# A change to a kernel

A Trainium2 kernel in raw Bass. Each change is traced through the code before it is run; then its result is given, and at the end why.

## The inputs

From the reference program:

~~~python
D_MODEL = 1024
BATCH = 1
SEQ = 512
DEPTH = 4
CTX_LEN = 256
GRID_W = 64
N_MIXERS = 3
WIDTH = D_MODEL
POOL_WINDOWS = (2, 4, 8, 16)
N_POOL_GROUPS = 4
POOL_GROUP = WIDTH // N_POOL_GROUPS
HEAD_DIM = 64
N_HEADS = WIDTH // HEAD_DIM
WIN_ROWS_MAX = 8
WIN_COLS = 16
CONV_WIDTH = 3
EPS = 1e-6
N_POOL_LAYERS = (DEPTH + 2) // 3
N_NA_LAYERS = (DEPTH + 1) // 3
N_CONV_LAYERS = DEPTH // 3
DEPTH_2 = 2
AXIS_DIM = HEAD_DIM // 2
ATTN_WIDTH = D_MODEL // 2
N_Q_HEADS = ATTN_WIDTH // HEAD_DIM
N_KV_HEADS = N_Q_HEADS // 4
KV_WIDTH = N_KV_HEADS * HEAD_DIM
FOURIER_WIDTH = D_MODEL // 4
FOURIER_GROUP = 64
N_FOURIER_GROUPS = FOURIER_WIDTH // FOURIER_GROUP
GMLP_WIDTH = D_MODEL // 4
GMLP_HEAD = 64
N_GMLP_HEADS = GMLP_WIDTH // GMLP_HEAD
CHUNK = 128
Q_BLOCK = 128
MIX_WIDTH = ATTN_WIDTH + FOURIER_WIDTH + GMLP_WIDTH
IN_WIDTH = ATTN_WIDTH + 2 * KV_WIDTH + FOURIER_WIDTH + 2 * GMLP_WIDTH
D_FF = 4 * D_MODEL
ROPE_THETA = 10000.0
_drawn_inputs = setup_inputs
def setup_inputs(seed=0):
    out = dict(first_inputs(seed))
    for name, value in second_inputs(seed + 1).items():
        if name != "x":
            out[name + "_2"] = value
    return out
def setup_inputs(seed=0):
    import zlib
    import numpy as np
    out = dict(_drawn_inputs(seed))
    spreads = {}
    factors = {'ctx': 2.821,
     'norm_g': 4.098,
     'ada_b': 3.607,
     'na_rpb': 8.0,
     'conv_db': 8.0,
     'final_g': 2.781,
     'ctx_2': 5.621,
     'norm1_g_2': 8.0,
     'norm2_g_2': 4.55,
     'q_norm_g_2': 8.0,
     'k_norm_g_2': 8.0,
     'gmlp_v_g_2': 8.0,
     'b_spatial_2': 8.0}
    for name, (base, spread) in spreads.items():
        noise = np.random.default_rng([zlib.crc32(name.encode()), seed]).standard_normal(out[name].shape)
        drawn = base * np.exp(spread * noise) if base else spread * noise
        out[name] = __import__('jax').numpy.asarray(drawn.astype(out[name].dtype))
    for name, factor in factors.items():
        out[name] = (out[name] * factor).astype(out[name].dtype)
    return out
~~~

## The kernel

This version passes the check below. Parts that the changes do not touch are left out, as marked.

~~~python
from contextlib import ExitStack
import numpy as np
from concourse import mybir
P = 128
D = 1024
KT = D // P
TX, TC = 512, 256
TT = TX + TC
NT = TT // P
EPS = 1e-6
F32 = mybir.dt.float32
F32R = mybir.dt.float32r
# ... lines 13 to 15 left out
GRID_W, ROWS, WIN = 64, 8, 16
NDR = 2 * 8 - 1
NDC = 2 * WIN - 1
NHEADS_NA = 16
PADL = 8
UX, UC = 0, TX + 2 * PADL
UW = TX + TC + 4 * PADL
# ... lines 23 to 26 left out
NA_BIAS_W = 5 * P
N_SECT = 24
DMA_SCRATCH = 2048
GELU_C = 0.7978845608028654
GELU_A = 0.044715
SECT0 = [0, 3, 6, 9, 12, 18]
ON_DVE = 6
CTX_SECT = {0, 1, 2, 3, 4} | set(range(12, 18)) | {18, 19}
class Step:
    def __init__(self, kind, T=None, m=None, src=None, ev=None, part=None, pair=None, grp=None, layer=None, sect=None,
                 nxT=0, k=None, g=None, c=None, x0=None, what=None, half=None, qt=None, st=None, eb=None, nk=None,
                 first=False, na=False, col=None, tile=None, q0=None, n0=None, nn=None, in_end=None, has_turn=False, late=False,
                 after=()):
        self.kind, self.T, self.m, self.src, self.ev, self.part, self.pair = kind, T, m, src, ev, part, pair
        self.grp, self.layer, self.sect, self.nxT, self.k, self.g, self.c = grp, layer, sect, nxT, k, g, c
        self.x0, self.what, self.half, self.qt, self.st, self.eb, self.nk = x0, what, half, qt, st, eb, nk
        self.first, self.na, self.col, self.tile, self.q0, self.n0, self.nn = first, na, col, tile, q0, n0, nn
        self.in_end, self.has_turn, self.after, self.late = in_end, has_turn, list(after), late
        self.turn, self.w, self.ada = None, None, []
        self.pt, self.reader, self.scores, self.trans, self.of, self.in_turn = 0, self, None, None, None, False
# ... lines 47 to 53 stand in the diff
        return None
    if s.kind in ("gtrans", "four1") or (s.kind == "unit" and s.ev in ACT_ONLY):
        return "act"
    return "dve"
def plan():
    steps = []
    ada_queue = [(s, k) for s in range(N_SECT) for k in range(KT)]
    results = []
    def add(kind, **a):
        s = Step(kind, **a)
        s.i = len(steps)
        steps.append(s)
        return s
    owed = [0]
    def with_ada(s, n=1):
        owed[0] += n
        for _ in range(min(2, owed[0]) if n else 0):
            if ada_queue:
                s.ada.append(ada_queue.pop(0))
                owed[0] -= 1
                if s.ada[-1] == (SECT0[4] - 1, KT - 1):
                    s.swap = True
                    break
    def half_unit(src, ev, T, part, m=0, **a):
        return add("unit" if part else "upart", src=src, ev=ev, T=T, m=m, part=part, has_turn=True, **a)
    def full(src, ev, T, m=0, after=(), chunks=1, **a):
        s = add("unit", src=src, ev=ev, T=T, m=m, part=None, has_turn=True, **a)
        s.after = list(after)
        if ev == "xupd" and m == KT - 1:
# ... lines 83 to 88 stand in the diff
        add("sq0", k=k, T=TT, x0=0)
# ... lines 90 to 100 stand in the diff
            add("cond_rows", k=0).after = [red]
        back = add("back", T=T)
        if g == 0:
            add("gain", g=g, T=T, sect=sect)
# ... lines 105 to 120 stand in the diff
                add("sq0", k=m, T=TC, x0=TX)
        y = []
        for half in range(2):
            for mm in range(4):
                m = half * 4 + mm
# ... lines 126 to 142 stand in the diff
        sc[n] = add("scores", na=True, pair=n // 8, half=n % 8 // 4, qt=n % 4, st=0, eb=n % 2, n0=n, nk=len(NA_CHUNKS[n % 4]))
        sc[n].after = [q, k]
    def na_trans(n):
        tr[n] = add("trans", na=True, eb=n % 2, col=n % 2 * P, nk=len(NA_CHUNKS[n % 4]), qt=n % 4)
# ... lines 147 to 149 left out
        soft[n] = add("soft", na=True)
        soft[n].scores, soft[n].trans = sc.get(n + 1), tr.get(n)
# ... lines 152 to 156 left out
        mm.after = [soft[n + 1], vt]
# ... lines 158 to 165 left out
    vt.after = [made["v"]]
    for n in range(n_steps):
# ... lines 168 to 170 left out
        if n + 1 < n_steps:
            src = cur if i == 7 else made
# ... lines 173 to 185 left out
        if i == 0 and t:
            vt = add("vtrans")
            vt.after = [made["v"]]
        if i == 7:
# ... lines 190 to 210 stand in the diff
        back.reader.back = back
    for L in range(2):
# ... lines 213 to 219 stand in the diff
            hn = add("hnorm", T=t, what=kind, m=m, layer=L, st=0)
            hn.after = [u]
            back = add("back", T=t)
            if kind == "sgv":
# ... lines 224 to 228 left out
        units = [("sk", 0, TT)] + [("sq", m, T) for m in range(4)] + [("v", 0, TT)]
        units += [("sf", 0, T), ("sf", 1, T), ("su", 0, T), ("su", 1, T), ("sgv", 0, T), ("sgv", 1, T)]
        hn_of = {}
        for j, (e, m, t) in enumerate(units):
# ... lines 233 to 241 stand in the diff
                if todo is not None:
                    hn_of[todo.what, todo.m] = head_steps(todo)
                if e == "sf" and m == 0:
                    vt = add("vtrans")
# ... lines 246 to 256 left out
        def four1():
            if four:
                m, n0 = four.pop(0)
# ... lines 260 to 262 left out
        hn.after = [last_in]
# ... lines 264 to 271 left out
        back = add("back", T=T)
        four1()
        back.reader = hn_of["sgv", 1] = add("gnorm", T=T, m=1, layer=L)
        back.reader.back = back
# ... lines 276 to 293 left out
        sc, tr, pv_of, soft = {}, {}, {}, {}
# ... lines 295 to 334 left out
            if values is not None:
                s_pv_out(values, tr[n])
        for n in (len(todo) - 2, len(todo) - 1) if both else (len(todo) - 4, len(todo) - 2):
            mm = s_pv(n)
# ... lines 339 to 353 stand in the diff
    for s in steps:
        if s.kind == "upart":
            s.turn, s.w = turn, w
        elif s.kind == "unit":
            if s.ev == "poolmix":
# ... lines 359 to 364 stand in the diff
            s.turn = turn
            turn += 1
        elif s.has_turn:
            s.turn = turn
            turn += 1
        elif s.idle:
            s.idle = turn
        elif s.in_turn:
            s.turn = turn
        elif s.of is not None:
# ... lines 375 to 381 stand in the diff
    a = d = 0
    for s in steps:
        s.a0, s.d0 = a, d
        a += ends_in(s) == "act"
        d += ends_in(s) == "dve"
        s.a1, s.d1 = a, d
    return steps, w, results
def build_blocks(nc, A, out):
    steps, n_units, results = plan()
    with ExitStack() as ctx:
        at = [DMA_SCRATCH + 128]
# ... lines 393 to 398 left out
        Xx = sb("x_lat", [P, KT, TX])
        xc_at = at[0]
        Xc = sb("x_ctx", [P, KT, TC])
        BIAS = [sb(f"bias{n}", [P, NA_BIAS_W], F32, xc_at + n * NA_BIAS_W * 4) for n in range(3)]
# ... lines 403 to 409 left out
        T = []
# ... lines 411 to 414 left out
        T1, T2, T3, T4 = T
        IDN, ONES, BONES, PERM = (sb(n, [P, P]) for n in ("ident", "ones", "head_ones", "rope_swap"))
        CS = sb("dft64", [P, 2 * P])
        MOD = sb("modulation", [P, N_SECT, 2, KT])
# ... lines 419 to 425 left out
        GA = sb("gain_cols", [P, 2, KT])
        ST = sb("softmax_stats", [P, 2, 8])
        EPSC, SQT = sb("eps", [P, 1]), sb("sqrt_tmp", [P, 1])
        RMS = sb("rms", [P, 2 * NT])
# ... lines 430 to 456 left out
        EX = [T4, T2]
# ... lines 458 to 461 left out
        PS = ctx.enter_context(nc.psum_tensor("turns", [P, 2, 1024], F32))
        SP_ = ctx.enter_context(nc.psum_tensor("scores", [P, 2, 1024], F32))
        def sem(name):
            return ctx.enter_context(nc.semaphore(name))
        raw_landed = [sem(f"raw_landed{n}") for n in range(2)]
        w_rounded, w_split = sem("w_rounded"), sem("w_split")
        ada_landed = [sem(f"ada_landed{n}") for n in range(2)]
        ada_done = sem("ada_done")
        crow_in, crow_tanh, crow_made = sem("cond_rows_in"), sem("cond_rows_tanh"), sem("cond_rows_made")
        cond_in = sem("cond_in")
        adx_in = [sem(f"ada_first_in{n}") for n in range(2 * KT)]
        turn_mm = sem("turn_mm")
        score_mm = [sem(f"score_mm{n}") for n in range(2)]
        act_done, dve_done = sem("act_done"), sem("dve_done")
        for_dve, for_act = sem("piece_for_dve"), sem("piece_for_act")
        act_own, dve_own = sem("act_own"), sem("dve_own")
# ... lines 478 to 483 stand in the diff
            if s.kind == "unit":
                turn_of_w[s.w] = s.turn
        step_of_turn = {s.turn: s for s in steps if s.has_turn and s.kind != "upart"}
# ... lines 487 to 492 stand in the diff
        first_ctx2 = [s for s in by_kind["sq0"] if s.x0 == TX][0]
        na_norm_end = [s for s in by_kind["ntile"] if s.g == 1][-1]
        four_first = [s for s in by_kind["four1"] if s.m == 0 and s.n0 == 0]
        sk_steps = [s for s in by_kind["unit"] if s.ev == "sk"]
        def segs(t):
            return [(0, TX)] if t == TX else [(0, TX), (TX, TC)]
# ... lines 499 to 503 left out
            return ap.rearrange("p (r b c) -> p b r c", b=4, r=ROWS, c=WIN)[:, q0 // P:q0 // P + 2]
        def paired(ap):
            return ap.rearrange("p (b r c) -> p b r c", b=2, r=ROWS, c=WIN)
# ... lines 507 to 514 stand in the diff
            sp.dma_start(CV[:], A["cond"]).then_inc(cond_in, 16)
            sp.dma_start(Xx[:], A["xT"].rearrange("(k p) t -> p k t", p=P)).then_inc(x_in, 16)
            sp.dma_start(Xc[:], A["ctxT"].rearrange("(k p) t -> p k t", p=P)).then_inc(x_in, 16)
            for dst, src in ((ONES, "ones"), (IDN, "ident"), (BONES, "bones"), (PERM, "perm"), (CS, "dft64"), (ADAB, "adab"),
                             (NG, "normg"), (PSC, "psc"), (CW, "cw"), (HG, "hg"), (EDGE, "edge")):
                sp.dma_start(dst[:], A[src]).then_inc(consts_in, 16)
            for n in range(2 * KT):
                sp.dma_start(ADX[n], A["adapack"][n % 2 * KT + n // 2]).then_inc(adx_in[n], 16)
            for c in range(2):
                sp.dma_start(CROW[:, c, :], A["crow"][c:c + 1, :].broadcast_to((P, D))).then_inc(crow_in, 16)
            for w in range(4):
                if w >= 2:
                    sp.wait_ge(w_split, w - 1)
                sp.dma_start(RAW[:, w % 2, :], A["wpack"][w]).then_inc(raw_landed[w % 2], 16)
            chunk = 2 * KT
            for s in steps:
                for _ in s.ada:
                    if chunk >= 2 * KT + 2:
                        sp.wait_ge(ada_done, chunk - 1 - 2 * KT)
                    sp.dma_start(ADR[:, chunk % 2, :], A["adapack"][chunk]).then_inc(ada_landed[chunk % 2], 16)
                    chunk += 1
                if s.swap:
                    sp.wait_ge(ada_done, chunk - 2 * KT)
                    for c in range(2):
                        sp.dma_start(CROW[:, c, :], A["crow"][2 + c:3 + c, :].broadcast_to((P, D))).then_inc(crow_in, 16)
                if s.kind == "unit" and turn_of_w[s.w] == s.turn and s.w + 4 < n_units:
                    w = s.w + 4
                    sp.wait_ge(w_split, w - 1)
                    sp.dma_start(RAW[:, w % 2, :], A["wpack"][w]).then_inc(raw_landed[w % 2], 16)
                if s is na_norm_end:
                    sp.wait_ge(dve_done, s.d1)
                    for n in range(2):
                        sp.dma_start(BIAS[n][:], A["bias"][n]).then_inc(bias_in[n], 16)
                if s.kind == "scores" and s.na and s.n0 + 2 < len(na_scores):
                    n = s.n0 + 2
                    if n >= 3:
                        sp.wait_ge(dve_done, na_scores[n - 3].reader.d1)
                    sp.dma_start(BIAS[n % 3][:], A["bias"][n]).then_inc(bias_in[n % 3], 16)
                if s is first_ctx2:
                    sp.wait_ge(dve_done, na_pv_end.d1)
# ... lines 555 to 561 stand in the diff
                    sp.dma_start(BS[:], A["bsp"][L]).then_inc(sp_in, 16)
                if s in four_first:
                    sp.wait_ge(turn_mm, s.in_end.turn + 1)
                    sp.dma_start(DC[:], A["dft_cos"]).then_inc(dft_in, 16)
                    sp.dma_start(DS[:], A["dft_sin"]).then_inc(dft_in, 16)
            for m, s in enumerate(results):
                sp.wait_ge(dve_done, s.d1)
                sp.dma_start(out[m * P:m * P + P, :], Xx[:, m, :]).then_inc(out_done, 16)
            sp.wait_ge(out_done, 16 * KT)
        @block.gpsimd
        def _(pool):
            for s in steps:
                if s in n_scaled:
                    x = s.scores
                    pool.wait_ge(dve_done, s.d1)
# ... lines 577 to 581 left out
        def _(pe):
            def wait_steps(after):
                a = max([x.a1 for x in after if ends_in(x) == "act"], default=0)
                d = max([x.d1 for x in after if ends_in(x) == "dve"], default=0)
                if a:
                    pe.wait_ge(act_done, a)
                if d:
                    pe.wait_ge(dve_done, d)
            def free_turn(s):
                if s.turn >= 2:
                    wait_steps([step_of_turn[s.turn - 2].reader])
            last_scores = [None, None]
            def free_scores(b, s):
                if last_scores[b] is not None:
                    wait_steps([last_scores[b].reader])
                last_scores[b] = s
            def keep_warm(n, turn=None):
                if turn is not None:
                    wait_steps([step_of_turn[turn - 2].reader])
                    dst = PS[:, turn % 2, 0:256]
                else:
                    if last_scores[1] is not None:
                        wait_steps([last_scores[1].reader])
                    dst = SP_[:, 1, 0:256]
# ... lines 606 to 631 stand in the diff
                    keep_warm(3)
                for x in (s, v) if v else (s,):
                    if x.part != 1:
                        pe.wait_ge(w_split, x.w + 1)
# ... lines 636 to 638 left out
                ks = list(range(KT))
                if s.part is not None:
                    ks = ks[s.part * 4:s.part * 4 + 4]
                if s.ev == "poolmix":
                    ks = [0, 1]
                if s.late:
                    ks = ks[4:] + ks[:4]
                lag = 2 if v else 0
                for j in range(len(ks) + lag):
                    if j < len(ks):
                        tile(s, ks[j], j == 0, j == len(ks) - 1)
                    if v and j >= lag:
# ... lines 651 to 656 stand in the diff
                    pe.wait_ge(consts_in, 16 * 11)
                    pe.wait_ge(dve_done, 1)
                    free_turn(s)
# ... lines 660 to 667 left out
                    ins.then_inc(turn_mm, 1)
                elif s.kind == "adared":
                    free_turn(s)
                    wait_steps(s.after)
                    for c in range(1 + (s.sect in CTX_SECT)):
                        for j in range(KT):
                            ins = pe.matmul(PS[:, b, c * KT + j:c * KT + j + 1], ACCS[c][:, j * P:j * P + P], ONES[:, 0:1],
# ... lines 675 to 694 stand in the diff
                    wait_steps(s.after)
                    free_scores(0, s)
                    for n in range(s.T // P):
                        ins = pe.matmul(SP_[:, 0, 2 * n:2 * n + 2], T2[:, n * P:n * P + P], BONES[:, 0:P:64], start=True, stop=True)
                    ins.then_inc(score_mm[0], 1)
                elif s.kind == "rope":
                    free_scores(1, s)
                    pe.matmul(SP_[:, 1, 0:TX], PERM[:], T1[:, 0:TX], start=True, stop=True).then_inc(score_mm[1], 1)
                elif s.kind == "vtrans":
# ... lines 704 to 707 left out
                    ins.then_inc(score_mm[1], 1)
                elif s.kind == "scores":
# ... lines 710 to 713 left out
                    if s.both:
# ... lines 715 to 718 left out
                        ins.then_inc(score_mm[s.st], 1)
# ... lines 720 to 724 left out
                    for n, (x, y) in enumerate(((qh, kh), (qh, kl), (ql, kh))):
                        if s.na:
                            _, at_l, at_c = score_at(s.qt)
# ... lines 728 to 734 left out
                elif s.kind == "trans":
                    if s.na:
                        wait_steps(s.after)
                        free_scores(1, s)
                        dst = SP_[:, 1, :]
                    else:
# ... lines 741 to 743 left out
                        dst = PS[:, b, :]
# ... lines 745 to 812 left out
        def _(act):
            given, taken, own = [0], [0], [0]
            def give(ins):
                given[0] += 1
                ins.then_inc(for_dve, 1)
            def take():
                taken[0] += 1
                act.wait_ge(for_act, taken[0])
            def chain(ins):
                own[0] += 1
                ins.then_inc(act_own, 1)
                act.wait_ge(act_own, own[0])
            def done(ins):
                ins.then_inc(act_done, 1)
            def load_table(f):
                chain(act.activation(SQT[:], EPSC[:], f))
            def scores_in(b, s):
                act.wait_ge(score_mm[b], s.fill)
            def round_unit(w):
                if w < n_units:
                    act.wait_ge(raw_landed[w % 2], 16 * (w // 2 + 1))
                    if w >= 3:
                        act.wait_ge(turn_mm, turn_of_w[w - 3] + 1)
                    act.activation(Wh[:, w % 3, :], RAW[:, w % 2, :], ACT.Copy).then_inc(w_rounded, 1)
            prev = None
            for s in steps + [None]:
# ... lines 839 to 843 left out
                if prev is not None and prev.kind == "ntile" and prev.g == 0 and prev.k == KT - 1:
                    round_unit(2)
                if prev is not None and (prev.kind == "cond_rows" or prev.swap):
                    n = 2 if prev.swap else 1
                    act.wait_ge(crow_in, 32 * n)
                    if prev.swap:
                        act.wait_ge(ada_done, KT * (SECT0[4] - 2))
                    else:
                        act.wait_ge(turn_mm, prev.after[0].turn + 1)
                    for c in range(2):
                        if c:
                            act.wait_ge(crow_made, 2 * n - 1)
                        act.activation(ACC[:], CROW[:, c, :], ACT.Tanh, scale=0.5).then_inc(crow_tanh, 1)
# ... lines 857 to 867 stand in the diff
                    act.wait_ge(act_done, s.a0)
# ... lines 869 to 875 stand in the diff
                    give(act.activation(CVT[:], CV[:], ACT.Tanh, scale=0.5))
                elif s.kind == "sq0":
                    if s.k == 0 and s.x0 == 0:
                        act.wait_ge(x_in, 32)
# ... lines 880 to 893 stand in the diff
                elif s.kind == "final":
                    take()
                    give(act.activation((T1, T2)[s.k % 2][:, 0:t], Xx[:, s.k, :], ACT.Square))
# ... lines 897 to 902 left out
                elif s.kind == "rope":
# ... lines 904 to 906 left out
                    if s.what == "sk":
                        dst = SKh[:, 0:t]
                    else:
                        dst = SQh[:, s.m, 0:t]
# ... lines 911 to 914 left out
                elif s.kind == "soft":
                    x = s.trans
                    if x is not None:
                        if s.na:
                            scores_in(1, x)
                            src = SP_[:, 1, 0:x.nk * P]
                        else:
                            act.wait_ge(turn_mm, x.turn + 1)
                            src = PS[:, x.turn % 2, 0:x.nk * P * (1 + x.both)]
# ... lines 924 to 927 left out
                    if x is not None:
                        st, ex, nk = ST[:, x.eb, :], EX[x.eb], x.nk * P
# ... lines 930 to 934 left out
                        else:
                            for j in range(1 + x.both):
                                part = slice(j * nk, j * nk + nk)
# ... lines 938 to 959 left out
                else:
# ... lines 961 to 970 left out
                    elif s.ev in ("gate", "cgate"):
                        give(act.activation(T1[:, 0:t], ps[:, 0:t], ACT.Tanh, scale=0.5))
                        if s.ev == "cgate":
                            take()
                            give(act.activation(Oh[:, m, :], T2[:, 0:t], ACT.Copy))
# ... lines 976 to 986 stand in the diff
                            act.activation(dst[:, TX:TT], ps[:, TX:TT], ACT.Copy)
                            give(act.activation(by_cols(dst[:, 0:TX]), by_rows(ps[:, 0:TX]), ACT.Copy))
                        else:
# ... lines 990 to 1012 left out
        def _(dve):
            taken, own = [0], [0]
            chunk = [0]
            def give(ins):
                ins.then_inc(for_act, 1)
            def take():
                taken[0] += 1
                dve.wait_ge(for_dve, taken[0])
            def chain(ins):
                own[0] += 1
                ins.then_inc(dve_own, 1)
                dve.wait_ge(dve_own, own[0])
            def done(ins):
                ins.then_inc(dve_done, 1)
            def scores_in(b, s):
                dve.wait_ge(score_mm[b], s.fill)
            def tt(dst, x, y, op):
                return dve.tensor_tensor(dst, x, y, op)
            def stt(dst, x, c, y, op0, op1):
                return dve.scalar_tensor_tensor(out=dst, in0=x, scalar=c, in1=y, op0=op0, op1=op1)
            def ada_chunk(sect, k):
# ... lines 1034 to 1037 left out
                both = sect in CTX_SECT
# ... lines 1039 to 1044 left out
            def cond_rows(n):
                for c in range(2):
                    dve.wait_ge(crow_tanh, 2 * n - 1 + c)
                    stt(CROW[:, c, :], ACC[:], 1.0, CROW[:, c, :], ALU.add, ALU.mult).then_inc(crow_made, 1)
# ... lines 1049 to 1057 stand in the diff
                        ins = dve.tensor_copy(T4[:, lo:lo + sz], sq[:, lo:lo + sz])
                    else:
                        ins = tt(T4[:, lo:lo + sz], T4[:, lo:lo + sz], sq[:, lo:lo + sz], ALU.add)
                return ins
            def window_means(s):
                w = WINDOWS[s.m // 2]
                chain(tt(T1[:, 1:UW], U[:, 0:UW - 1], U[:, 1:UW], ALU.add))
                cur, lo, hi, width = T1, 1, UW, 2
                while width < w:
                    d = width // 2
                    nxt = T2 if cur is T1 else T1
                    lo, hi = lo + d, hi - d
                    chain(tt(nxt[:, lo:hi], cur[:, lo - d:hi - d], cur[:, lo + d:hi + d], ALU.add))
                    cur, width = nxt, width * 2
                parts = [(PADL, 0, TX)] + ([(UC + PADL, TX, TC)] if s.T == TT else [])
# ... lines 1073 to 1094 left out
            for s in steps:
                b = None if s.turn is None else s.turn % 2
                ps = None if b is None else PS[:, b, :]
# ... lines 1098 to 1148 left out
                        split_unit(1)
                elif s.kind == "sq0":
                    take()
# ... lines 1152 to 1161 stand in the diff
                        normed(s, 0)
                    if s.k < KT - 1:
# ... lines 1164 to 1170 stand in the diff
                elif s.kind == "final":
                    if s.k == 0:
                        scores_in(0, s.back)
                    for k in ([0, 1] if s.k == 0 else [s.k + 1] if s.k < KT - 1 else []):
# ... lines 1175 to 1190 left out
                elif s.kind == "rope":
# ... lines 1192 to 1204 left out
                    hi, lo = (SKh[:, 0:t], SKl[:, 0:t]) if s.what == "sk" else (SQh[:, s.m, 0:t], SQl[:, s.m, 0:t])
# ... lines 1206 to 1210 left out
                elif s.kind == "soft":
                    x = s.scores
                    if x is not None:
                        st, ex, nk = ST[:, x.eb, :], EX[x.eb], x.nk * P
                        scores_in(x.st, x)
                        if s.na:
                            dve.wait_ge(bias_in[x.n0 % 3], 16 * (x.n0 // 3 + 1))
                            s0 = score_at(x.qt)[0]
                            bias = BIAS[x.n0 % 3][:, 0:nk]
# ... lines 1220 to 1272 left out
                elif s.kind == "unit":
# ... lines 1274 to 1284 left out
                        take()
                        done(rest(Ol[:, m, :], T2[:, 0:t], Oh[:, m, :]))
                    elif s.ev == "poolmix":
                        give(stt(T2[:, 0:t], ps[:, 0:t], PSC[:, s.layer, m:m + 1], G[:, m, 0:t], ALU.mult, ALU.mult))
# ... lines 1289 to 1300 stand in the diff
                        hi, lo = (Qh, Ql) if s.ev == "q" else (Kh, Kl)
                        p = s.pair % 2
                        if s.ev == "k":
                            rest(lo[:, p, TX:TT], ps[:, TX:TT], hi[:, p, TX:TT])
# ... lines 1305 to 1330 left out
                if s.kind == "ntile" and s.g == 0 and s.k == KT - 1:
# ... lines 1332 to 1365 left out
    tok = np.arange(TX)
# ... lines 1367 to 1376 left out
    at = np.full((4, ROWS, WIN, NA_BIAS_W), NDR * NDC + 1)
# ... lines 1378 to 1414 left out
        for part in (0, 1, 3, 2):
# ... lines 1416 to 1420 left out
        for part in (1, 2, 0, 3):
# ... lines 1422 to 1425 left out
    for L in range(2):
# ... lines 1427 to 1447 left out
    bias = [i["ada_b"][L][s * D:s * D + D] for L in range(4) for s in range(3)]
# ... lines 1449 to 1475 left out
~~~

## The check

Each version is built for the chip and then run in the instruction-level simulator with its race detector on. The run must end, and the outputs must be finite and agree with the reference within bounds. A version can fail by a data race, a semaphore race, a deadlock, NaN or inf, wrong values, a read of memory that it has not written, or a refusal by the build. The simulator fills memory that was never written with NaN and refuses most reads of bytes that still belong to an earlier tile.

## Change 1, to the kernel above

~~~diff
--- before.py
+++ after.py
@@ -47,7 +47,15 @@
         self.partner, self.joined, self.back, self.fill = None, False, None, 0
         self.idle = 0
         self.swap = False
+        self.tok, self.twin, self.split, self.inline, self.inside = None, None, None, False, {}
         self.both = False
+def parts_of(s):
+    if s.tok is not None:
+        return [(int(s.tok[0] >= TX), *s.tok)]
+    return [(0, 0, TX)] if s.T == TX else [(0, 0, TX), (1, TX, TC)]
+HALVES = {TX: ((0, TC), (TC, TC)), TT: ((0, TX), (TX, TC))}
+def scale_at(lo):
+    return TX if lo == TC else lo
 ACT_ONLY, DVE_ONLY = {"u", "v", "cg", "sk", "sq", "sf"}, {"cv", "cb"}
 def ends_in(s):
     if s.kind in ("upart", "scores", "trans", "pvmm", "back", "cond_rows"):
@@ -83,6 +91,8 @@
             owed[0] += 1
             chunks = 0
         with_ada(s, chunks)
+        if ev == "xupd" and a["nxT"]:
+            add("xsum", T=T, m=m)
         return s
     add("silu_c")
     for k in range(KT):
@@ -90,11 +100,60 @@
     first = add("adafirst")
     add("adape", sect=0, has_turn=True)
     del ada_queue[:2 * KT]
+    def updated_norm(src, T, after, sect_u, g, sect, late=False):
+        for m in range(KT - 3):
+            full(src, "xupd", T, m, after=after if m == 0 else (), sect=sect_u, nxT=T, late=late and m == 0)
+        at = {}
+        def part(m, tok):
+            at[m, tok] = s = add("unit", src=src, ev="xupd", T=T, m=m, sect=sect_u, nxT=T, has_turn=True)
+            s.tok, s.twin = tok, at.get((m, a))
+            if tok is a:
+                s.twin = None
+                if m < KT - 1:
+                    with_ada(s)
+                else:
+                    owed[0] += 1
+            at[m, tok, "sum"] = x = add("xsum", T=T, m=m)
+            x.tok = tok
+        def stat(tok):
+            s = add("nstat", T=T, g=g, sect=sect)
+            s.tok, s.after = tok, [at[KT - 1, tok, "sum"]]
+            return s
+        def spread(tok, st):
+            s = add("back", T=T)
+            s.tok, s.after = tok, [st]
+            return s
+        def tiles_of(tok, back, ks):
+            for k in ks:
+                tiles[tok].append(add("ntile", T=T, k=k, g=g, sect=sect))
+                tiles[tok][-1].tok, tiles[tok][-1].back = tok, back
+            back.reader = tiles[tok][-1]
+        a, b = HALVES[T]
+        tiles = {a: [], b: []}
+        part(KT - 3, a)
+        part(KT - 2, a)
+        part(KT - 1, a)
+        assert not ada_queue or ada_queue[0][0] > sect + 1
+        add("gain", g=g, T=T, sect=sect)
+        part(KT - 3, b)
+        st = stat(a)
+        part(KT - 2, b)
+        back = spread(a, st)
+        tiles_of(a, back, range(2))
+        part(KT - 1, b)
+        tiles_of(a, back, range(2, 4))
+        st_b = stat(b)
+        tiles_of(a, back, range(4, 6))
+        back_b = spread(b, st_b)
+        tiles_of(a, back, range(6, KT))
+        tiles_of(b, back_b, range(KT))
+        st_b.inline = back_b.inline = True
+        return (a, tiles[a]), (b, tiles[b]), {3: [st_b], 6: [back_b]}
     def norm(T, g, sect):
         if g:
             assert not ada_queue or ada_queue[0][0] > sect + 1
             add("gain", g=g, T=T, sect=sect)
-        add("nstat", T=T, g=g, sect=sect, has_turn=True)
+        add("nstat", T=T, g=g, sect=sect)
         if g == 0:
             red = add("adared", sect=1, has_turn=True)
             red.after = [first]
@@ -105,16 +164,17 @@
         tiles = [add("ntile", T=T, k=k, g=g, sect=sect) for k in range(KT)]
         back.reader, tiles[0].back = tiles[-1], back
         return tiles
-    def join(u, v):
+    def join(u, v, split=None):
         u.partner, v.joined = v, True
-    def pool_layer(L, T, nxT):
-        tiles = norm(T, L, SECT0[L])
+        if split is not None:
+            u.split, u.inside = split[0:2], split[2]
+    def pool_layer(L, T, tiles, split):
         d = []
         us = []
         for m in range(KT):
             us.append(full("H", "u", T, m, after=tiles if m < 2 else ()))
             d.append(add("pool", T=T, m=m))
-        join(us[0], us[1])
+        join(us[0], us[1], split)
         for m in range(KT):
             full("H", "gate", T, m, chunks=2 if L == 0 and m < 4 else 1)
             if L == 3:
@@ -126,17 +186,16 @@
                 s = add("unit", src="D", ev="poolmix", T=T, m=m, part=None, grp=mm, layer=L // 3, has_turn=True)
                 s.after = d[-1:]
                 y.append(s)
-        for m in range(KT):
-            full("H", "xupd", T, m, after=y if m == 0 else (), sect=SECT0[L] + 2, nxT=nxT)
-    pool_layer(0, TT, TT)
-    tiles = norm(TT, 1, SECT0[1])
+        return y
+    y = pool_layer(0, TT, norm(TT, 0, SECT0[0]), None)
+    split = updated_norm("H", TT, y, SECT0[0] + 2, 1, SECT0[1])
     seq = ["q", "k", "g", "v"]
     made = {}
     def first_of_pair(j, e):
-        made[e] = full("H", e, TT if e in "kv" else TX, 0, after=tiles if j < 2 else (), pair=0)
+        made[e] = full("H", e, TT if e in "kv" else TX, 0, pair=0)
     for j, e in enumerate(seq[:3]):
         first_of_pair(j, e)
-    join(made["q"], made["k"])
+    join(made["q"], made["k"], split)
     n_steps = KT * 8
     sc, tr, pv, soft = {}, {}, {}, {}
     def na_scores(n, q, k):
@@ -190,21 +249,20 @@
             made = cur or made
     na_pv_out(n_steps - 2, na_pv(n_steps - 2))
     tile_of = [pv[8 * t + 6] for t in range(KT)]
-    for m in range(KT):
-        full("O", "xupd", TX, m, after=tile_of if m == 0 else (), sect=SECT0[1] + 2, nxT=TX)
-    tiles = norm(TX, 2, SECT0[2])
+    split = updated_norm("O", TX, tile_of, SECT0[1] + 2, 2, SECT0[2])
     y = []
     for m in range(KT):
         for j, e in enumerate(["cg", "cv", "cb", "cgate"]):
-            u = full("H", e, TX, m, after=tiles if m == 0 and j < 2 else ())
+            u = full("H", e, TX, m)
             if m == 0 and j == 1:
-                join(before, u)
+                join(before, u, split)
             before = u
         y.append(u)
+    split = updated_norm("O", TX, y, SECT0[2] + 2, 3, SECT0[3])
+    y = pool_layer(3, TX, (), split)
     for m in range(KT):
-        full("O", "xupd", TX, m, after=y if m == 0 else (), sect=SECT0[2] + 2, nxT=TX)
-    pool_layer(3, TX, TX)
-    add("nstat", T=TX, g=None, sect=None, has_turn=True)
+        full("H", "xupd", TX, m, after=y if m == 0 else (), sect=SECT0[3] + 2, nxT=TX)
+    add("nstat", T=TX, g=None, sect=None)
     back = add("back", T=TX)
     for k in range(KT):
         back.reader = add("final", k=k, T=TX)
@@ -213,7 +271,9 @@
         both = L == 0
         T = TT if both else TX
         sect = SECT0[4 + L]
-        tiles = norm(TT, 4 + L, sect)
+        tiles = norm(TT, 4, sect) if both else ()
+        split = None if both else split
+        first_tile = tiles[0] if both else split[0][1][0]
         todo, rp = None, None
         def head_steps(u):
             kind, m, t = u.what, u.m, u.T
@@ -233,9 +293,10 @@
             if j < 2:
                 u = full("H", e, t, m, after=tiles, layer=L, what=e)
                 if j:
-                    join(sk, u)
+                    join(sk, u, split)
                 else:
                     sk = u
+                    sk.first_tile = first_tile
                     hn_of["sk", 0] = head_steps(u)
             else:
                 first = half_unit("H", e, t, 0, m=m)
@@ -339,15 +400,16 @@
             mm.has_turn = True
             s_pv_out(n, mm)
         ready = [pv_of[0], pv_of[1], pv_of[2], pv_of[3], mix[0], mix[1], gsp[0], gsp[1]]
-        for m in range(KT):
-            full("H", "xupd", T, m, after=ready if m == 0 else (), sect=sect + 2, nxT=T, late=m == 0)
-        tiles = norm(T, 6 + L, sect + 3)
+        split = updated_norm("H", T, ready, sect + 2, 6 + L, sect + 3, late=True)
         for c in range(4):
-            hid = [full("H", "mlp", T, m, after=tiles if c == 0 and m < 2 else ()) for m in range(KT)]
+            hid = [full("H", "mlp", T, m) for m in range(KT)]
             if c == 0:
-                join(hid[0], hid[1])
+                join(hid[0], hid[1], split)
+            if c == 3 and L == 0:
+                split = updated_norm("M", T, hid, sect + 5, 5, SECT0[5])
+                continue
             for m in range(KT):
-                s = full("M", "xupd", T, m, after=hid if m == 0 else (), sect=sect + 5, nxT=T if c == 3 and L == 0 else 0)
+                s = full("M", "xupd", T, m, after=hid if m == 0 else (), sect=sect + 5, nxT=0)
                 if c == 3 and L == 1:
                     results.append(s)
     turn, w = 0, 0
@@ -359,6 +421,8 @@
                 s.w = w
                 if s.grp == 3:
                     w += 1
+            elif s.twin is not None:
+                s.w = s.twin.w
             else:
                 s.w = w
                 w += 1
@@ -375,7 +439,7 @@
             s.turn = s.of.turn
     fills = [0, 0]
     for s in steps:
-        n = {"hnorm": 0, "back": 0, "rope": 1, "vtrans": 1, "scores": s.st, "trans": 1 if s.na else None}.get(s.kind)
+        n = {"hnorm": 0, "back": 0, "nstat": 1, "rope": 1, "vtrans": 1, "scores": s.st, "trans": 1 if s.na else None}.get(s.kind)
         if n is not None:
             fills[n] += 1
             s.fill = fills[n]
@@ -478,6 +542,7 @@
         consts_in, x_in = sem("consts_in"), sem("x_in")
         bias_in = [sem(f"bias_in{n}") for n in range(3)]
         ex_scaled = sem("probabilities_scaled")
+        tile_scaled = sem("tile_scaled")
         ctx2_in, dft_in, sp_in, out_done = sem("ctx2_in"), sem("dft_in"), sem("sp_in"), sem("out_done")
         turn_of_w = {}
         for s in steps:
@@ -487,6 +552,7 @@
         by_kind = {}
         for s in steps:
             by_kind.setdefault(s.kind, []).append(s)
+        nth_tile = {s: n + 1 for n, s in enumerate(by_kind["ntile"])}
         na_scores = [s for s in by_kind["scores"] if s.na]
         n_scaled = {s: n + 1 for n, s in enumerate(s for s in by_kind["soft"] if not s.na and s.scores is not None)}
         na_pv_end = [s for s in by_kind["pv"] if s.na][-1]
@@ -507,8 +573,8 @@
         def score_at(qt):
             local = (len(NA_CHUNKS[qt]) - 2) * P
             return (TX - local, TX - local, TX) if qt < 2 else (TX - TC, TX, TX - TC)
-        def xseg(lo, m):
-            return Xx[:, m, :] if lo == 0 else Xc[:, m, :]
+        def xseg(lo, m, sz):
+            return Xx[:, m, lo:lo + sz] if lo < TX else Xc[:, m, lo - TX:lo - TX + sz]
         block = ctx.enter_context(nc.Block())
         @block.sync
         def _(sp):
@@ -555,7 +621,7 @@
                     sp.dma_start(Xc[:], A["ctxT_2"].rearrange("(k p) t -> p k t", p=P)).then_inc(ctx2_in, 16)
                 if s in sk_steps:
                     L = sk_steps.index(s)
-                    sp.wait_ge(dve_done, s.after[0].d1)
+                    sp.wait_ge(dve_done, s.first_tile.d1)
                     sp.dma_start(ROPC[:], A["rope_cos"]).then_inc(sp_in, 16)
                     sp.dma_start(ROPS[:], A["rope_sin"]).then_inc(sp_in, 16)
                     sp.dma_start(WS[:], A["wsp"][L]).then_inc(sp_in, 16)
@@ -606,26 +672,60 @@
                 for _ in range(n):
                     pe.matmul(dst, ONES[:], CS[:], start=True, stop=True)
             src_of = {"H": (Hh, Hl), "O": (Oh, Ol), "M": (Mh, Ml), "D": (Dh, Dl)}
-            def three_pass(dst, wh, wl, xh, xl, t, first, last):
+            def three_pass(dst, wh, wl, xh, xl, parts, first, last):
                 for n, (w, x) in enumerate(((wh, xh), (wh, xl), (wl, xh))):
-                    for lo, sz in segs(t):
+                    for _, lo, sz in parts:
                         ins = pe.matmul(dst[:, lo:lo + sz], w, x[:, lo:lo + sz], start=first and n == 0,
                                         stop=last and n == 2)
                 return ins
-            def tile(s, k, first, last):
+            def tile(s, k, first, last, parts=None, final=True):
                 if len(s.after) == KT:
                     wait_steps(s.after[k:k + 1])
                 xh, xl = src_of[s.src]
                 col = (s.grp * 2 + k if s.ev == "poolmix" else k) * P
                 x = s.m // 2 * 2 + k if s.ev == "poolmix" else k
                 ins = three_pass(PS[:, s.turn % 2, :], Wh[:, s.w % 3, col:col + P], Wl[:, s.w % 3, col:col + P],
-                                 xh[:, x, :], xl[:, x, :], s.T, first and s.part != 1, last and s.part != 0)
-                if last and s.part != 0:
+                                 xh[:, x, :], xl[:, x, :], parts or parts_of(s), first and s.part != 1, last and s.part != 0)
+                if last and final and s.part != 0:
                     ins.then_inc(turn_mm, 1)
+            def stat_sums(s):
+                for n in range(s.T // P) if s.tok is None else range(s.tok[0] // P, sum(s.tok) // P):
+                    ins = pe.matmul(SP_[:, 1, n:n + 1], T4[:, n * P:n * P + P], ONES[:, 0:1], start=True, stop=True)
+                ins.then_inc(score_mm[1], 1)
+            def scale_back(s):
+                for n in range(s.T // P) if s.tok is None else range(s.tok[0] // P, sum(s.tok) // P):
+                    c = n * P if s.tok is None else scale_at(s.tok[0]) + n * P - s.tok[0]
+                    ins = pe.transpose(SP_[:, 0, c:c + P], T3[:, n * P:n * P + P], IDN[:])
+                ins.then_inc(score_mm[0], 1)
+            def pair_by_parts(u, v):
+                for tok, tiles in u.split:
+                    both = [x for x in (u, v) if tok[0] < x.T]
+                    lag = 2 * (len(both) - 1)
+                    for j in range(KT + lag):
+                        if tok[0] == 0:
+                            for x in u.inside.get(j, ()):
+                                wait_steps(x.after)
+                                if x.kind == "nstat":
+                                    free_scores(1, x)
+                                    stat_sums(x)
+                                else:
+                                    last_scores[0] = x
+                                    scale_back(x)
+                        for x, k in zip(both, (j, j - lag)):
+                            if tok[0] == 0 and k == 0:
+                                pe.wait_ge(w_split, x.w + 1)
+                                free_turn(x)
+                            if 0 <= k < KT:
+                                if x is both[0]:
+                                    wait_steps(tiles[k:k + 1])
+                                tile(x, k, k == 0, k == KT - 1, [(None, *tok)], sum(tok) == x.T)
             def unit(s):
                 if s.joined:
                     return
                 v = s.partner
+                if s.split:
+                    pair_by_parts(s, v)
+                    return
                 if v:
                     keep_warm(8)
                 if s.ev == "poolmix" and s.T == TX:
@@ -651,6 +751,8 @@
                         tile(v, j - lag, j == lag, j == len(ks) + lag - 1)
             for s in steps:
                 b = None if s.turn is None else s.turn % 2
+                if s.inline:
+                    continue
                 if s.kind in ("unit", "upart"):
                     unit(s)
                 elif s.kind == "adape":
@@ -675,20 +777,22 @@
                                             start=True, stop=True)
                     ins.then_inc(turn_mm, 1)
                 elif s.kind == "nstat":
-                    if s.g != 0:
+                    if s.tok is None and s.g != 0:
                         keep_warm(26 if s.g == 4 else 8)
-                    pe.wait_ge(dve_done, s.d0)
-                    free_turn(s)
-                    for n in range(s.T // P):
-                        ins = pe.matmul(PS[:, b, n:n + 1], T4[:, n * P:n * P + P], ONES[:, 0:1], start=True, stop=True)
-                    ins.then_inc(turn_mm, 1)
+                    if s.tok is None:
+                        pe.wait_ge(dve_done, s.d0)
+                    else:
+                        wait_steps(s.after)
+                    free_scores(1, s)
+                    stat_sums(s)
                 elif s.kind == "back":
-                    keep_warm(2)
-                    pe.wait_ge(dve_done, s.d0)
+                    if s.tok is None:
+                        keep_warm(2)
+                        pe.wait_ge(dve_done, s.d0)
+                    else:
+                        wait_steps(s.after)
                     free_scores(0, s)
-                    for n in range(s.T // P):
-                        ins = pe.transpose(SP_[:, 0, n * P:n * P + P], T3[:, n * P:n * P + P], IDN[:])
-                    ins.then_inc(score_mm[0], 1)
+                    scale_back(s)
                 elif s.kind == "hnorm":
                     if s.what == "sgv" and s.m:
                         keep_warm(6)
@@ -857,11 +961,12 @@
                 prev = s
                 if s is None or s.kind in ("cond_rows", "upart", "adared", "pool", "spgate", "adape", "scores", "trans", "pvmm", "back", "gnorm", "gain", "adafirst"):
                     continue
-                if s.kind == "unit" and (s.ev in DVE_ONLY or (s.ev == "xupd" and not s.nxT)):
+                if s.kind == "unit" and (s.ev in DVE_ONLY or s.ev == "xupd"):
                     continue
-                if KT - 1 in (s.k if s.kind == "sq0" and s.x0 == 0 else None, s.m if s.kind == "unit" and s.ev == "xupd" else None):
+                if KT - 1 in (s.k if s.kind == "sq0" and s.x0 == 0 else None,
+                              s.m if s.kind == "xsum" and parts_of(s)[0][1] == 0 else None):
                     load_table(ACT.Sqrt)
-                by_piece = s.kind == "soft" and not s.na and s.trans is not None
+                by_piece = s.kind == "ntile" or s.kind == "soft" and not s.na and s.trans is not None
                 if s.d0 and not by_piece:
                     act.wait_ge(dve_done, s.d0)
                 if s.a0 and not by_piece:
@@ -869,7 +974,7 @@
                 b = None if s.turn is None else s.turn % 2
                 ps = None if b is None else PS[:, b, :]
                 t = s.T
-                if s.turn is not None and not (s.kind == "unit" and s.ev == "xupd"):
+                if s.turn is not None:
                     act.wait_ge(turn_mm, s.turn + 1)
                 if s.kind == "silu_c":
                     act.wait_ge(cond_in, 16)
@@ -880,14 +985,20 @@
                     if s.k == 0 and s.x0 == TX:
                         act.wait_ge(ctx2_in, 16)
                     for lo, sz in ([(TX, TC)] if s.x0 else segs(TT)):
-                        ins = act.activation(T1[:, lo:lo + sz], xseg(lo, s.k), ACT.Square)
+                        ins = act.activation(T1[:, lo:lo + sz], xseg(lo, s.k, sz), ACT.Square)
                     give(ins)
                 elif s.kind == "nstat":
-                    give(act.activation(RMS[:, 0:t // P], ps[:, 0:t // P], ACT.Sqrt, bias=EPSC[:], scale=1.0 / D))
+                    scores_in(1, s)
+                    n0, n1 = parts_of(s)[0][1] // P, sum(parts_of(s)[-1][1:]) // P
+                    give(act.activation(RMS[:, n0:n1], SP_[:, 1, n0:n1], ACT.Sqrt, bias=EPSC[:], scale=1.0 / D))
+                elif s.kind == "xsum":
+                    for _, lo, sz in parts_of(s):
+                        ins = act.activation(T1[:, lo:lo + sz], xseg(lo, s.m, sz), ACT.Square)
+                    give(ins)
                 elif s.kind == "ntile":
-                    take()
+                    act.wait_ge(tile_scaled, nth_tile[s])
                     src = (T1, T2)[s.k % 2]
-                    for c, (lo, sz) in enumerate(segs(t)):
+                    for c, lo, sz in parts_of(s):
                         ins = act.activation(Hh[:, s.k, lo:lo + sz], src[:, lo:lo + sz], ACT.Identity,
                                              bias=MOD[:, s.sect, c, s.k:s.k + 1], scale=1.0)
                     give(ins)
@@ -976,11 +1087,6 @@
                     elif s.ev == "poolmix":
                         take()
                         give(act.activation(Hh[:, m, 0:t], T2[:, 0:t], ACT.Copy))
-                    elif s.ev == "xupd":
-                        take()
-                        for lo, sz in segs(s.nxT):
-                            ins = act.activation(T1[:, lo:lo + sz], xseg(lo, m), ACT.Square)
-                        give(ins)
                     elif s.ev in ("q", "k"):
                         dst = (Qh if s.ev == "q" else Kh)[:, s.pair % 2]
                         if s.ev == "k":
@@ -1049,9 +1155,10 @@
                 dve.wait_ge(crow_made, 2 * n)
             def normed(s, k):
                 dst = (T1, T2)[k % 2]
-                for c, (lo, sz) in enumerate(segs(s.T)):
-                    ins = stt(dst[:, lo:lo + sz], xseg(lo, k), GA[:, c, k:k + 1], SP_[:, 0, lo:lo + sz], ALU.mult, ALU.mult)
-                give(ins)
+                for c, lo, sz in parts_of(s):
+                    at = scale_at(lo)
+                    ins = stt(dst[:, lo:lo + sz], xseg(lo, k, sz), GA[:, c, k:k + 1], SP_[:, 0, at:at + sz], ALU.mult, ALU.mult)
+                ins.then_inc(tile_scaled, 1)
             def sum_squares(k, parts, sq=T1):
                 for lo, sz in parts:
                     if k == 0:
@@ -1152,10 +1259,14 @@
                     done(sum_squares(s.k, [(TX, TC)] if s.x0 else segs(TT)))
                 elif s.kind == "nstat":
                     take()
-                    n = t // P
-                    chain(dve.reciprocal(RMS[:, 0:n], RMS[:, 0:n]))
-                    done(dve.tensor_copy(T3[:, 0:t].rearrange("p (n f) -> p n f", f=P),
-                                         RMS[:, 0:n].unsqueeze(2).broadcast_to((P, n, P))))
+                    lo, hi = parts_of(s)[0][1], sum(parts_of(s)[-1][1:])
+                    n0, n1 = lo // P, hi // P
+                    chain(dve.reciprocal(RMS[:, n0:n1], RMS[:, n0:n1]))
+                    done(dve.tensor_copy(T3[:, lo:hi].rearrange("p (n f) -> p n f", f=P),
+                                         RMS[:, n0:n1].unsqueeze(2).broadcast_to((P, n1 - n0, P))))
+                elif s.kind == "xsum":
+                    take()
+                    done(sum_squares(s.m, [x[1:] for x in parts_of(s)]))
                 elif s.kind == "ntile":
                     if s.k == 0:
                         scores_in(0, s.back)
@@ -1164,7 +1275,7 @@
                         normed(s, s.k + 1)
                     take()
                     src = (T1, T2)[s.k % 2]
-                    for c, (lo, sz) in enumerate(segs(t)):
+                    for c, lo, sz in parts_of(s):
                         ins = stt(Hl[:, s.k, lo:lo + sz], src[:, lo:lo + sz], MOD[:, s.sect, c, s.k:s.k + 1],
                                   Hh[:, s.k, lo:lo + sz].bitcast(F32), ALU.add, ALU.subtract)
                     done(ins)
@@ -1289,12 +1400,8 @@
                         take()
                         done(rest(Hl[:, m, 0:t], T2[:, 0:t], Hh[:, m, 0:t]))
                     elif s.ev == "xupd":
-                        for c, (lo, sz) in enumerate(segs(t)):
-                            ins = stt(xseg(lo, m), ps[:, lo:lo + sz], MOD[:, s.sect, c, m:m + 1], xseg(lo, m), ALU.mult, ALU.add)
-                        if s.nxT:
-                            give(ins)
-                            take()
-                            ins = sum_squares(m, segs(s.nxT))
+                        for c, lo, sz in parts_of(s):
+                            ins = stt(xseg(lo, m, sz), ps[:, lo:lo + sz], MOD[:, s.sect, c, m:m + 1], xseg(lo, m, sz), ALU.mult, ALU.add)
                         done(ins)
                     elif s.ev in ("q", "k"):
                         take()
~~~

### Trace

1. Hunks in order.
 - `Step` gains `tok`, `twin`, `split`, `inline`, `inside`; `parts_of`, `HALVES` and `scale_at` give column ranges.
 - `full` adds an `xsum` step after an `xupd` that feeds a norm.
 - `updated_norm` splits the last three `xupd` units, the statistic, the scale and the tiles into token halves.
 - `nstat` loses its turn and moves from `PS` to `SP_[:, 1, n]`, with a `fill` on `score_mm[1]`.
 - `join` takes `split`; the callers pass it for q/k, cg/cv, us[0]/us[1], hid[0]/hid[1], and sk/sq when `L` is 1.
 - `twin` shares a weight index. A new semaphore `tile_scaled` replaces `for_act` for `normed`. `xseg` takes a size.
 - The SP wait for the rope DMAs uses `s.first_tile` instead of `s.after[0]`.
 - PE gains `stat_sums`, `scale_back`, `pair_by_parts` and a `final` flag on `tile`.
 - ACT and DVE move the squares to `xsum`, and ACT's `ntile` no longer waits for `d0` and `a0`.

2. Column ranges. For T=768 the halves are (0,512) and (512,256); for T=512 they are (0,256) and (256,256). `scale_back` for half b writes `c = scale_at(tok[0]) + n*P - tok[0]`: at T=768, n=4,5 give 512, 640; at T=512, n=2,3 also give 512, 640. `normed` reads at `scale_at(lo)` = 512 in both cases. Writer and reader agree. Half b lies one 2 KiB bank past half a, so the inline transpose does not meet DVE reading half a's scale.

3. Does skipping `free_scores(0, x)` for the inline `back` expose columns 512:768? `back` a ran `free_scores(0, s)`, which waits for the earlier user's reader, and half a only touches columns 0:512. That closes it.

4. Statistics. `stat_sums` writes `SP_[:, 1, n:n+1]`; st_b calls `free_scores(1, x)`, so it waits for st_a's DVE end. ACT waits by `scores_in(1, s)`, and `fills` counts "nstat" in bank pair 1 in step order. PE issues st_b later than its list position; are other fills of bank 1 issued between? Only tiles, back_b and the first pair lie between, and they use none. The count holds.

5. T1, T2 and T4 under interleaving. `xsum` of half b writes T1 columns of b while tiles of a write T1 and T2 columns of a: disjoint. T4 is accumulated per half, and `stat_sums` of a reads only a's columns. Tile b 0 overwrites T1 of b after DVE itself took and summed `xsum` 7b. No overlap remains.

6. Dropping `d0` in ACT's `ntile`: can it write `Hh` under a reading matmul? `tile_scaled` for the first a tile comes from DVE after it handled `xupd` of part 7a, 5b and 6b. Part 7b reads only columns of b, and tiles of a write only columns of a. Tiles of b follow DVE's handling of part 7b. DVE gives two increments at k=0, one at k=1..6 and none at k=7, eight per half, matching `nth_tile`. These writes stay apart.

7. Deadlock around the inline steps. At j=3 PE issues st_b before it waits for tile a 3. DVE's list has tiles a 0..3, then nstat b, then tiles 4, 5. PE has waited only for tiles 0..2 by then, so nothing needed lies behind nstat b. At j=6 back_b is issued with only tiles 0..5 awaited, ahead of tiles b. No cycle.

8. Accumulation within a bank. For T=512 both halves of a pair lie in one bank, and half b's first matmul has `start=True`. The Trainium skill's PSUM page says that such a matmul clears the written bits of the bank, not the data. Half a's groups are finished by then, since the j loop runs to `KT + lag`. No partial sum is lost.

9. Turn increments, q/k. `tile(..., sum(tok) == x.T)` decides which half increments `turn_mm`. q has T=512, k has T=768. In (0,512) q's last tile increments (512 == 512) and k's does not. In (512,256) `both` is [k], lag is 0, and k increments at 768. q's turn is the lower one, so the counter rises in turn order. For cg/cv, us[0]/us[1] and the hidden pairs both widths are equal, and the first unit's lead of two keeps the order.

10. Turn increments, sk/sq. `units = [("sk", 0, TT)] + [("sq", m, T) for m in range(4)]`, and `T = TT if both else TX`. At `L` = 1 the pair is therefore sk with T=768 first and sq with T=512 second, joined by `join(sk, u, split)`. The split comes from `updated_norm("M", T, hid, sect + 5, 5, SECT0[5])` with T=TT at `L` = 0, so its halves are (0,512) and (512,256). Let sk's turn be n and sq's n+1.
 - First half: both = [sk, sq], lag 2. At j=7 sk's tile 7 has `final` = (512 == 768), false: no increment. At j=9 sq's tile 7 has `final` = (512 == 512), true: `turn_mm` rises from n to n+1.
 - Second half: `tok[0] < x.T` leaves both = [sk], lag 0. For k=0..7 sk writes columns 512:768 of its `PS` slot, and increments only at k=7, to n+2.
 So sq's increment stands in for sk's.

11. Does anything else keep the reader back? sk is in `ACT_ONLY`; ACT runs `act.wait_ge(dve_done, s.d0)`, then `act.wait_ge(turn_mm, s.turn + 1)`. The second is n+1, met at the end of the first half. The first needs `dve_done` through the eighth b tile, because all b tiles precede sk in the list. PE's own `wait_steps(tiles[k:k + 1])` at k=7 waits for that same DVE value before it issues the last three matmuls into columns 512:768. Both engines are released by one event, and nothing printed orders the matmuls before ACT's reads. ACT's sk body is left out, but sk was planned with T=TT and `SKh[:, 0:t]` takes t columns, so its evacuation covers this bank.

12. The skill's PSUM page names TensorE writing and ScalarE reading one bank × quadrant at once as a collision, and it says the chip does not arbitrate. The old pair loop put sk's increment after its full accumulation and two tiles ahead of sq's, so the new half order opened this gap.

13. A second place, the rope DMAs. At `L` = 1 `s.first_tile` is `split[0][1][0]`, tile a 0, which precedes part 7b of the M-sourced update. Before, that tile followed every `xupd`. Whether `ROPC` or `WS` share bytes with what part 7b reads lies in left-out lines, so this stays open and carries no weight.

14. Weights: parts a and b of m=5,6,7 share w, and `turn_of_w` keeps the later turn, since its loop overwrites. The three slots of `Wh` hold the three live units. The line that calls `round_unit` for later units is left out.

15. Weighing. The inverted `turn_mm` increments in the sk/sq pair leave ACT's read of sk's upper bank unordered against PE's final matmuls on every schedule. Wrong values could follow, but the race detector should meet the unordered PSUM access first. The semaphore itself is raised by PE alone and in order, so a semaphore race is the less likely label. The forecast is a data race on `PS` at `L` = 1.

Verdict before the run: it fails with a data race (chance of passing: 6 in 100).

### Result

The version failed with a data race.

~~~text
PsumBankConflict: PSUM bank conflict (core 0): Activation READ(turns) and the earlier PE WRITE(turns) both use PSUM bank 3, partitions 0-31, and nothing orders them: the earlier instruction is PE instruction #11025 and engine Activation is only synchronized with PE instructions through #11001.
Prior Instruction I-13817 :  PE Matmult out=[dt.float32@turns_set+1536:[[2048, 128], [1, 256]]] in=[dt.float32r@h_hi_54_set+5888:[[6144, 128], [1, 256]], dt.float32r@w_lo_58_set+896:[[3072, 128], [1, 128]]] start_tensor_calc=False stop_tensor_calc=True tile_size=(128, 128) tile_position=(0, 0)  update:S[turn_mm]++1
Current Instruction I-20191 : ACT Activation wait:S[turn_mm]>=332 out=[dt.float32@tmp1_62_set:[[800, 128], [1, 768]]] in=[dt.float32@turns_set+1024:[[2048, 128], [1, 768]], 0, dt.float32@head_gains_79_set+5:[[8, 128], [1, 1]], 0] func=ActivationFunctionType.Copy 
~~~

## Trying a fix

Step 10 found this fault. The Activation wait `turn_mm>=332` makes sk's turn 331, whose slot has banks 2 and 3. PE #11025, `turns_set+1536` with `turn_mm++1`, is sk's closing matmul; sq's earlier increment satisfied 332. The repair tried here is to restore increment order.

~~~diff
--- before.py
+++ after.py
@@ -719,5 +719,8 @@
                                 if x is both[0]:
                                     wait_steps(tiles[k:k + 1])
-                                tile(x, k, k == 0, k == KT - 1, [(None, *tok)], sum(tok) == x.T)
+                                if x is u or v.T >= u.T or k < KT - 1:
+                                    tile(x, k, k == 0, k == KT - 1, [(None, *tok)], sum(tok) == x.T)
+                if v.T < u.T:
+                    tile(v, KT - 1, False, True, [(None, 0, v.T)])
             def unit(s):
                 if s.joined:
~~~

sq's last tile now follows sk's second half, so sk raises turn_mm to 332 and sq to 333. This also keeps the weight slot of sk until its last matmul. sq's accumulation stays open longer, but in bank 0, which sk does not touch; its input tile was already awaited. Equal-width pairs and q/k are unchanged. The main risk is a later fault in the second depth-2 layer, or the rope DMA question of step 13. Chance of passing: 82 in 100.

The patched version passed the check.

The run confirms the restored order in the simulator; the patched version was not run on a chip. The patch cures the fault and keeps the token halves. It gives up completing sq before the upper half of sk: sq's last tile now waits behind sk's tiles. It also moves the release of sk's weight slot, which `round_unit` takes by `turn_mm`; no run tested that alone. Step 13's rope DMA question stays open.

## Why change 1 failed

A wait for at least a count names no producer, so with one `turn_mm` read as `s.turn + 1`, the count must not reach `s.turn + 1` before that turn's last matmul, whichever matmul carries the increment. Incrementing in turn order, each turn at its own last matmul, is the way this kernel keeps that. This rule comes from the code and the message. Before the change the pair loop filled all columns of sk two tiles ahead of sq.

A chip could be harmed (not run): the Trainium skill's PSUM page says colliding reads return wrong data, and sk could also be read before its accumulation ends.

The trace in hindsight. Right, by the real cause. Steps 10 and 11 decided it, and both hold. Recounted: 8 tiles of three matmuls each are the 24 between #11001 and #11025, beside the ends at j = 7 and j = 9 and the `tile_scaled` count of eight per half. Step 11 inferred the width of sk's evacuation, whose lines are left out; the message's 768-column read confirms it. Steps 13 and 14 left doubts on unseen lines: the patched version keeps the `first_tile` wait and the shared `w`, and the simulator raised nothing there; that settles nothing about a chip.

To carry over. When work that shares one counter is reordered, check that each count a reader waits for is still reached only after the last instruction whose result it reads. For joined pairs split by columns, check this for each pair's widths: here the wider first unit finished last.
